# Transformer blocks with attention, gated linear attention and SwiGLU feed-forward layers

A Trainium2 kernel in Tile, and a series of changes to it. Each change is traced through the code, then its result is given.

The kernel streams 517 weight units of 128 by 1024 through five `stage` slots; `halves` splits a unit into a high part on ScalarE and a low part on VectorE, and TensorE multiplies the parts into PSUM banks. In a feed-forward layer `produce` takes one pair of gate and up units at a time, and `operand` keeps it `LAG` tiles ahead of the down projection. Side work sits in two queues: `unit` pops entries from the front of `b.bg`, and `after` places chores that `tick` counts down in blocks, one block for each `mmw` call on a 128 by 128 weight block. A `Norm` lets the matmuls run on unscaled inputs and supplies its row scale later through the chores `sums` and `end`. The framework derives semaphores and slots from the order in which instructions are traced, so a read is held only for writes traced before it.

## The inputs

The reference program's inputs, by name, type and shape:

~~~text
x: float32 [1, 256, 1024]
mem: float32 [1, 256, 1024]
ffn1_norm: float32 [2, 1024]
ffn1_w_gate: float32 [2, 1024, 2816]
ffn1_w_up: float32 [2, 1024, 2816]
ffn1_w_down: float32 [2, 2816, 1024]
mix_norm: float32 [2, 1024]
ev_w_in: float32 [1, 1024, 2304]
ev_conv_w: float32 [1, 3, 512]
ev_sinks: float32 [1, 8]
ev_w_out: float32 [1, 1024, 1024]
od_w_in: float32 [1, 1024, 2048]
od_w_out: float32 [1, 1024, 1024]
rel_bias: float32 [32, 8]
xa_norm: float32 [2, 1024]
xa_w_q: float32 [2, 1024, 512]
xa_w_kv: float32 [2, 1024, 1024]
xa_w_o: float32 [2, 512, 1024]
mem_norm: float32 [1024]
ffn2_norm: float32 [2, 1024]
ffn2_w_gate: float32 [2, 1024, 2816]
ffn2_w_up: float32 [2, 1024, 2816]
ffn2_w_down: float32 [2, 2816, 1024]
final_norm: float32 [1024]
p_2: float32 [1, 1, 256, 256]
ffn1_norm_2: float32 [1, 1024]
ffn1_w_in_2: float32 [1, 1024, 5632]
ffn1_w_out_2: float32 [1, 2816, 1024]
mix_norm_2: float32 [1, 1024]
w_in_2: float32 [1, 1024, 2576]
conv_w_2: float32 [1, 31, 512]
conv_b_2: float32 [1, 512]
conv_ln_g_2: float32 [1, 512]
conv_ln_b_2: float32 [1, 512]
gate_w_up_2: float32 [1, 16, 256]
gate_b_2: float32 [1, 256]
gla_norm_2: float32 [1, 512]
w_out_2: float32 [1, 1024, 1024]
ffn2_norm_2: float32 [1, 1024]
ffn2_w_in_2: float32 [1, 1024, 5632]
ffn2_w_out_2: float32 [1, 2816, 1024]
ple_norm_2: float32 [1, 1024]
ple_w_gate_2: float32 [1, 1024, 1024]
ple_w_proj_2: float32 [1, 256, 1024]
final_norm_2: float32 [1024]
~~~

## The kernel

This version passes the check below. Parts that the changes do not touch are left out, as marked.

~~~python
import math
from contextlib import ExitStack, contextmanager, nullcontext
import numpy as np
import concourse.bass as bass
import concourse.tile as tile
from concourse import mybir
from concourse._compat import with_exitstack
F32 = mybir.dt.float32
F32R = mybir.dt.float32r
U32 = mybir.dt.uint32
AF = mybir.ActivationFunctionType
ALU = mybir.AluOpType
AX = mybir.AxisListType
PSUM = bass.MemoryType.PSUM
DRAM = bass.MemoryType.DRAM
P = 128
T = 256
D = 1024
ND = D // P
DFF = 2816
NFF = DFF // P
UW = 1024
N_UNITS = 517
LAG = 3
HOLD, HOLD2, ASET = 0b11000, 0b100000, 0b10000
XS, XT = 8, (6, 5, 5, 4)
RATE, R_QK, R_V, R_R, R_O, NA = 5, 5, 9, 10, 5, 12
RAW_QK, RAW_V, RAW_R = False, True, True
CONV_AT, CONV_WAIT, CONV_SQ, CONV_RMS = 1, 0, 6, 6
GATE_AT, O_SUM, O_SPREAD = 12, 4, 6
DE1, DE2, DE3, PW = 3, 8, 5, 22
WARM, FIRST, LATE = 9, 36, 7
CUT = 256
EPS = 1e-6
NEG = -1e30
_PC = {}
# ... lines 37 to 47 left out
N_PC = _n
class Norm:
    def __init__(self, b, h2, finish):
        self.b, self.h2, self.finish = b, h2, finish
        self.f32 = None
        self.sq = [None, None]
        self.state = 0
        self.gap = 12
        self.waiting = []
    def __call__(self, k):
        return self.h2[:, k, :, :], self.f32 and self.f32[:, k, :]
    def close(self, wait=0, gap=None):
        gap = self.gap if gap is None else gap
        if self.state == 0:
            self.state = 1
            def sums():
                self._rt, spread = self.finish(self)
                self.state = 2
                def end():
                    self._rb = spread()
                    self.state = 3
                    for f in self.waiting:
                        f()
                self.b.after(gap, end)
            self.b.after(wait, sums)
    def then(self, f):
        self.close()
        if self.state == 3:
            f()
        else:
            self.waiting.append(f)
    @property
    def rt(self):
        self.close()
        while self.state < 2:
            self.b.hurry()
        return self._rt
    @property
    def rb(self):
        self.close()
        while self.state < 3:
            self.b.hurry()
        return self._rb
class Builder:
    def __init__(self, ctx, tc, wflat):
        self.ctx, self.tc, self.nc = ctx, tc, tc.nc
        self.wflat = wflat
        self.specs = []
        self.bg = []
        self.rate = 1
        self.chores = []
# ... lines 99 to 102 left out
        self.cpool = e(tc.tile_pool(name="cpool", bufs=1))
        self.stage = e(tc.tile_pool(name="stage", bufs=5))
        self.wpool = e(tc.tile_pool(name="wpool", bufs=7))
        self.work = e(tc.tile_pool(name="work", bufs=2))
        self.small = e(tc.tile_pool(name="small", bufs=4))
        self.psw = e(tc.tile_pool(name="psw", bufs=4, space=PSUM))
        self.psa = e(tc.tile_pool(name="psa", bufs=4, space=PSUM))
        self.dram = e(tc.tile_pool(name="dram", bufs=1, space=DRAM))
    def staged(self, spec):
        u = len(self.specs)
        self.specs.append(spec)
        st = self.stage.tile([P, UW], F32, tag="st", name="st")
        return st, self.wflat[u * P * UW:(u + 1) * P * UW].rearrange("(p c) -> p c", p=P)
    def halves(self, st, w, s):
        self.since += 1
        with self.tc.issue_after(self.square.ins) if self.square and ASET >> self.since & 1 else nullcontext():
            hi = self.nc.scalar.copy(w[0][:, s], st[:, s])
        ahead = self.last if HOLD >> self.since & 1 else self.spread if HOLD2 >> self.since & 1 else None
        with self.tc.issue_after(ahead.ins) if ahead else nullcontext():
            lo = self.nc.vector.tensor_tensor(w[1][:, s], st[:, s], w[0][:, s].bitcast(F32), op=ALU.subtract)
        return hi, lo
    def wtile(self):
        return tuple(self.wpool.tile([P, UW], F32R, tag=t, name=t) for t in ("whi", "wlo")) + (None,)
    def after(self, blocks, f):
        if blocks <= 0:
            f()
        else:
            self.chores.append([blocks, f])
    def hurry(self):
        self.chores.pop(0)[1]()
    def unit(self, *slabs, raw=False):
        st, src = self.staged(slabs)
        self.nc.sync.dma_start(st, src)
        if raw:
            self.run_bg(self.raw_rate)
            return None, None, st
        w = self.wtile()
        self.halves(st, w, slice(0, UW))
        self.run_bg()
        return w
    def first_units(self, specs, x, x_in, n, g, hold):
        st = [self.staged(spec) for spec in specs]
        w = [self.wtile() for _ in specs]
        part = [slice(c * UW // 4, (c + 1) * UW // 4) for c in range(4)]
        sync, act = self.nc.sync, self.nc.scalar
        behind = {}
        def then(f, *args):
            with ExitStack() as stack:
                for ins in behind.values():
                    stack.enter_context(self.tc.issue_after(ins))
                done = f(*args)
            behind.update((i.ins.engine, i.ins) for i in done)
        def load_x(p):
            return [sync.dma_start(x[:, 2 * p:2 * p + 2, :], x_in[:, 2 * p:2 * p + 2, :])]
        def load_w(queue, u, c):
            return [queue.dma_start(st[u][0][:, part[c]], st[u][1][:, part[c]])]
        def silu_table():
            t = self.small.tile([P, 8], F32, tag="v", name="table")
            return [act.activation(t[:, 0:1], self.ones[:, 0:1], AF.Silu)]
        for c in range(4):
            then(load_x, c)
            then(load_w, act, 0, c)
            then(load_w, sync, 1, c)
        then(silu_table)
        for c in range(4):
            then(self.norm_pair, n, c, x, g, False, ND)
            for u in range(2):
                then(self.halves, st[u][0], w[u], part[c])
            if c == 1:
                then(lambda: [self.nc.vector.memset(hold, 0.0)])
        def squares():
            for p in range(4):
                self.sq_pair(n, p, x, 0)
        self.bg[:0] = [squares]
        n.close(wait=FIRST, gap=8)
        return w
    def warm_up(self, n):
        bank = self.psa.tile([P, 512], F32, tag="abank", name="abank")
        for _ in range(n):
            self.nc.tensor.matmul(bank[:, 0:P], self.ones, self.ones, start=True, stop=True)
    def run_bg(self, n=None):
        for _ in range(min(n or self.rate, len(self.bg))):
            self.bg.pop(0)()
    def colspec(self, name, l, cols):
        return tuple((name, l, slice(k * P, (k + 1) * P), cols) for k in range(ND))
    def colunit(self, name, l, cols, raw=False):
        return self.unit(*self.colspec(name, l, cols), raw=raw)
    def rowunit(self, name, l, rows):
        return self.unit((name, l, rows, slice(0, D)))
    def blocks(self, order):
        for i in range(0, len(order), 8):
            u = self.unit(*order[i:i + 8])
            for c in range(len(order[i:i + 8])):
                yield u, c
    def vunit(self, name, l, u, c0, raw=False):
        return self.unit(raw=raw, *[(name, l, slice(k * P, (k + 1) * P), slice(c0, c0 + 512)) for k in (2 * u, 2 * u + 1)])
# ... lines 199 to 218 left out
    def tick(self, blocks=1):
        if self.chores:
            self.chores[0][0] -= blocks
            if self.chores[0][0] <= 0:
                self.hurry()
    def proj(self, units, h, kouter=False, pool=None):
        pool = pool or self.psw
        banks = []
        for i in range(0, len(units), 2):
            banks.append(pool.tile([P, 2, T], F32, tag="bank", name="bank"))
        order = [(c, k) for c in range(len(units)) for k in range(ND)]
        if kouter:
            order.sort(key=lambda ck: ck[1])
        for c, k in order:
            self.mm3(banks[c // 2][:, c % 2, :], units[c], k, h(k),
                     first=(k == 0 and c % 2 == 0), last=(k == ND - 1))
        return banks
    def projw(self, units, h, kouter=False):
# ... lines 237 to 239 left out
        if kouter:
            order.sort(key=lambda ck: ck[1])
        for c, k in order:
            if k == 0:
                banks[c] = self.psw.tile([P, 2, T], F32, tag="bank", name="bank")
            self.mmw(banks[c], units[c], k, h(k), first=(k == 0), last=(k == ND - 1))
            if k == ND - 1:
                if c % 2 == 0:
                    sums.append(self.work.tile([P, 2, T], F32, tag="sum", name="sum", bufs=4))
# ... lines 249 to 252 left out
    def vproj(self, name, l, c0, h, raw=False):
        banks = [self.psw.tile([P, 512], F32, tag="bank", name="bank") for _ in range(2)]
        mm = self.nc.tensor.matmul
        for u in range(ND // 2):
            hi, lo, w = self.vunit(name, l, u, c0, raw)
            order = [(kk, t) for kk in range(2) for t in range(2)]
            if u == ND // 2 - 1:
                order.sort(key=lambda kt: kt[1])
            for kk, t in order:
                k = 2 * u + kk
# ... lines 263 to 275 left out
    def values(self, v, banks, rt):
        self.nc.vector.tensor_scalar_mul(v[:, 0, :], banks[0], rt[:, 0:1])
        self.nc.scalar.mul(v[:, 1, :], banks[1], rt[:, 1:2])
    @contextmanager
    def acts(self, n):
        self.n_acts += 1
        with self.tc.tile_pool(name=f"act{self.n_acts}", bufs=n) as self.act:
            yield
    def split(self, src, name="a"):
        nc = self.nc
        a = self.act.tile([P, 2, T], F32R, tag="a2", name="a2")
        nc.scalar.copy(a[:, 0, :], src)
        nc.vector.tensor_tensor(a[:, 1, :], src, a[:, 0, :].bitcast(F32), op=ALU.subtract)
        return a, None
    def accumulate(self, parts, finish, tail=2):
        banks = [self.psa.tile([P, 2, T], F32, tag="abank", name="abank") for _ in range(4)]
# ... lines 292 to 303 left out
    def accumulatew(self, name, l, rows, operand, finish, late=None):
# ... lines 305 to 309 left out
        for i in range(n):
            a = operand(i)
            if banks is None:
                banks = [self.psa.tile([P, 2, T], F32, tag="abank", name="abank") for _ in range(4)]
# ... lines 314 to 318 left out
        for d in range(4, ND):
            bank = self.psw.tile([P, 2, T], F32, tag="bank", name="bank")
# ... lines 321 to 325 left out
    def norm_begin(self, finish=None):
        h2 = self.hpool.tile([P, ND, 2, T], F32R, tag="h2", name="h2")
        return Norm(self, h2, finish or self.norm_end)
    def norm_tile(self, n, d, x, g, vector=6):
# ... lines 330 to 338 left out
        return hi, self.last
    def norm_pair(self, n, p, x, g, squares=True, vector=6):
        for d in (2 * p, 2 * p + 1):
            done = self.norm_tile(n, d, x, g, vector)
        if squares:
            self.sq_pair(n, p, x, 0)
        return done
    def sq_pair(self, n, p, x, which, g2=None):
        nc = self.nc
        if p == 0:
            n.sq[which] = dst = self.work.tile([P, 2, T], F32, tag="sqa", name="sqa")
        else:
            dst = self.work.tile([P, 2, T], F32, tag="sq", name="sq")
        if g2 is None:
            self.square = nc.scalar.activation(dst, x[:, 2 * p:2 * p + 2, :], AF.Square)
        else:
            for e in range(2):
                d = 2 * p + e
                self.square = nc.scalar.activation(dst[:, e, :], x[:, d, :], AF.Square, scale=g2[:, d:d + 1])
        acc = n.sq[which]
        if p:
            nc.vector.tensor_tensor(acc, acc, dst, op=ALU.add)
        if p == 3:
            nc.vector.tensor_tensor(acc[:, 0, :], acc[:, 0, :], acc[:, 1, :], op=ALU.add)
    def sq_tile(self, n, d, x):
# ... lines 364 to 367 left out
        dst = self.work.tile([P, 2, T], F32, tag="sq", name="sq")[:, 0, :]
        self.square = nc.scalar.activation(dst, x[:, d, :], AF.Square)
        nc.vector.tensor_tensor(acc[:, 0, :], acc[:, 0, :], dst, op=ALU.add)
    def sumsq(self, n, which=0):
        a = n.sq[which][:, 0, :]
        return self.colsum([[a[:, t * P:(t + 1) * P]] for t in range(2)], 2)
    def colsum(self, srcs, ncol):
        ps = self.psw.tile([P, 512], F32, tag="bank", name="bank")
        for c, lst in enumerate(srcs):
            for i, s in enumerate(lst):
                self.nc.tensor.matmul(ps[:, c:c + 1], s, self.ones[:, 0:1], start=(c == 0 and i == 0),
                                      stop=(i == len(lst) - 1), skip_group_check=True)
        return ps[:, 0:ncol]
    def rsqrt(self, ss, n, scale, extra=None):
        nc = self.nc
        v = self.small.tile([P, 8], F32, tag="v", name="v")[:, 0:n]
        r = self.small.tile([P, 8], F32, tag="r", name="r")[:, 0:n]
        if extra is None:
            nc.vector.tensor_scalar(v, ss, scale, EPS, op0=ALU.mult, op1=ALU.add)
        else:
            nc.vector.scalar_tensor_tensor(v, ss, scale, extra, op0=ALU.mult, op1=ALU.mult)
            nc.vector.tensor_scalar_add(v, v, EPS)
        self.mark = nc.gpsimd.tensor_tensor(r, v, self.mhalf[:, 0:n], op=ALU.pow)
        return r
    def diags(self, col, n, act=False):
        dg = []
        for i in range(n):
            d = self.small.tile([P, P], F32, tag="dg", name="dg")
# ... lines 396 to 401 left out
    def bcast(self, dg):
        ps = self.psw.tile([P, 512], F32, tag="bank", name="bank")
        for i, d in enumerate(dg):
            self.nc.tensor.matmul(ps[:, i * P:(i + 1) * P], self.ones, d, start=True, stop=True)
        return ps[:, 0:len(dg) * P]
    def bcast_sb(self, dg, pool=None, tag="rb"):
        ps = self.bcast(dg)
        rb = (pool or self.work).tile([P, T], F32, tag=tag, name=tag)
        self.nc.vector.tensor_copy(rb, ps)
        return rb
    def norm_end(self, n):
        rt = self.rsqrt(self.sumsq(n), 2, 1.0 / D)
        dg = self.diags(rt, 2)
        return rt, lambda: self.bcast_sb(dg)
    def rb2(self, n, w=2):
        return n.rb.unsqueeze(1).to_broadcast([P, w, T])
    def ffn(self, n, *args, **kw):
        with self.acts(NFF):
            self.swiglu(n, *args, **kw)
    def swiglu(self, n, gate, up, down, finish, first=None, late=None):
# ... lines 422 to 425 left out
        def act(j, gu):
            nc.vector.tensor_tensor(gu, gu, self.rb2(n), op=ALU.mult)
            sg = self.work.tile([P, T], F32, tag="sg", name="sg")
            nc.scalar.activation(sg, gu[:, 0, :], AF.Silu)
            a = self.work.tile([P, T], F32, tag="a", name="a")
            nc.vector.tensor_tensor(a, sg, gu[:, 1, :], op=ALU.mult)
            acts[j] = self.split(a)
        def produce():
            j = nxt[0]
            nxt[0] = j + 1
            specs = [self.colspec(m, l, slice(c + j * P, c + (j + 1) * P)) for m, l, c in (gate, up)]
            us = first(specs) if first and j == 0 else [self.unit(*sp) for sp in specs]
            s = self.projw(us, n, kouter=(j == 0))[0]
            n.then(lambda: pending.append((j, s)))
            for _ in range(min(2, len(pending))):
                act(*pending.pop(0))
        def operand(j):
            while nxt[0] < min(j + 1 + LAG, NFF):
                produce()
            while acts[j] is None:
                n.rb
                act(*pending.pop(0))
            return acts[j]
        self.accumulatew(*down, [slice(j * P, (j + 1) * P) for j in range(NFF)], operand, finish, late)
    def softmax_block(self, heads, score, tb, s, sink=None):
# ... lines 451 to 454 left out
        mx = self.small.tile([P, 4, 2], F32, tag="mx", name="mx")
        den = self.small.tile([P, 4, 2], F32, tag="den", name="den")
        for i, h in enumerate(heads):
            ps = self.psa.tile([P, 512], F32, tag="abank", name="abank")
# ... lines 459 to 463 left out
        nm = self.small.tile([P, 4, 2], F32, tag="nm", name="nm")
        if sink is not None:
            sk = sink[:, h0:h0 + nh].unsqueeze(2).to_broadcast([P, nh, 2])
            nc.vector.tensor_tensor(mx, mx, sk, op=ALU.max)
            es = self.small.tile([P, 4, 2], F32, tag="es", name="es")
# ... lines 469 to 481 left out
    def transpose_probs(self, pool, s):
        nc = self.nc
        pt0 = pool.tile([P, 2, T], F32, tag="pt0", name="pt0", bufs=4)
        pt1 = pool.tile([P, 2, P], F32, tag="pt1", name="pt1", bufs=4)
        for i in range(2):
            ps = self.psw.tile([P, 512], F32, tag="bank", name="bank")
# ... lines 488 to 492 left out
    def bias_tile(self, pool, which, g):
        tb = pool.tile([P, 4, T], F32, tag="tb", name="tb")
        f = self.fdram[which]
        src = bass.AP(tensor=f.tensor, offset=f.offset + 4 * g * 384, ap=[[1, P], [384, 4], [1, T]])
        self.nc.gpsimd.dma_start(tb, src)
        return tb
def _permuted_heads(base):
    idx = []
    for t in range(4):
        idx.append(np.concatenate([np.arange(64) + base + t * 64, np.arange(64) + base + (4 + t) * 64]))
    return idx
@with_exitstack
def two_block_kernel(ctx: ExitStack, tc: tile.TileContext, x_in, mem_in, p_in, params, sinks, table, onehot,
                     gate_up, last_gain, consts, wflat, out):
    nc = tc.nc
    b = Builder(ctx, tc, wflat)
    cp = b.cpool
    b.hpool = ctx.enter_context(tc.tile_pool(name="hpool", bufs=1))
    x = cp.tile([P, ND, T], F32, tag="x", name="x")
    g0 = cp.tile([P, ND], F32, tag="g0", name="g0")
    nc.scalar.dma_start(g0, params[:, _PC["ffn1_norm0"]:_PC["ffn1_norm0"] + ND])
    pc = cp.tile([P, N_PC], F32, tag="pc", name="pc")
    cst = cp.tile([P, 3 * P], F32, tag="cst", name="cst")
    b.ident = cst[:, 0:P]
    b.ones = cp.tile([P, P], F32, tag="ones", name="ones")
    nc.vector.memset(b.ones, 1.0)
    b.mhalf = cp.tile([P, 48], F32, tag="mhalf", name="mhalf")
    nc.vector.memset(b.mhalf, -0.5)
    b.warm_up(WARM)
    def gain(name, n=8):
        c = _PC[name]
        return pc[:, c:c + n]
    def mid(name, l):
        return gain(f"{name}{l}")
    def updater(n, g):
        def f(p, bank):
            xs = x[:, 2 * p:2 * p + 2, :]
            nc.vector.tensor_tensor(xs, bank, xs, op=ALU.add)
            b.norm_pair(n, p, x, g)
        return f
# ... lines 533 to 542 left out
    def double_end(n):
        r1 = b.rsqrt(b.sumsq(n), 2, 1.0 / D)
        dg1 = b.diags(r1, 2)
        dg = []
        def squares():
            for p in range(4):
                b.sq_pair(n, p, x, 1, gain("final_norm"))
        def second():
            r1q = b.small.tile([P, 2], F32, tag="r1q", name="r1q")
            nc.vector.tensor_tensor(r1q, r1, r1, op=ALU.mult)
            r2 = b.rsqrt(b.sumsq(n, 1), 2, 1.0 / D, extra=r1q)
            rt = b.small.tile([P, 2], F32, tag="r12", name="r12")
            nc.vector.tensor_tensor(rt, r1, r2, op=ALU.mult)
            dg.extend(b.diags(rt, 2))
        b.after(DE1, squares)
        b.after(DE2, second)
        def spread():
            rb = b.bcast_sb(dg)
            rb1 = b.bcast_sb(dg1, cp, "rb1")
            g = gain("final_norm")
            b.bg += [lambda: None] * 8
            b.bg += [lambda d=d: nc.vector.scalar_tensor_tensor(x[:, d, :], x[:, d, :], g[:, d:d + 1], rb1,
                                                                op0=ALU.mult, op1=ALU.mult) for d in range(ND)]
            return rb
        return None, spread
    sk = cp.tile([P, 8], F32, tag="sk", name="sk")
    b.fdram = []
    n = b.norm_begin()
    with tc.tile_pool(name="mpool", bufs=1) as mp:
        def mem_end(n):
            rt = cp.tile([P, 2], F32, tag="mrt", name="mrt")
            nc.vector.tensor_copy(rt, b.rsqrt(b.sumsq(n), 2, 1.0 / D))
            dg = b.diags(rt, 2)
            return rt, lambda: b.bcast_sb(dg, cp, "mrb")
        memn = Norm(b, mp.tile([P, ND, 2, T], F32R, tag="m2", name="m2"), mem_end)
        def early(kvp):
            tbl = kvp.tile([33, P], F32, tag="tbl", name="tbl")[:, 0:8]
            oh = kvp.tile([33, 768], F32, tag="oh", name="oh")
            mem = kvp.tile([P, ND, T], F32, tag="mem", name="mem")
            def loads():
                for dst, src in ((tbl, table), (oh, onehot), (sk, sinks.partition_broadcast(P))):
                    nc.gpsimd.dma_start(dst, src)
            def load_mem():
                for p in range(4):
                    nc.sync.dma_start(mem[:, 2 * p:2 * p + 2, :], mem_in[:, 2 * p:2 * p + 2, :])
            def by_distance(i):
                ps = b.psw.tile([P, 512], F32, tag="bank", name="bank")
                nc.tensor.matmul(ps[0:8, 0:384], tbl, oh[:, i * 384:(i + 1) * 384], start=True, stop=True)
                fs = kvp.tile([8, 384], F32, tag="fs", name="fs")
                nc.vector.tensor_copy(fs, ps[0:8, 0:384])
                fd = b.dram.tile([8, 384], F32, tag=f"fd{i}", name="fd")
                nc.gpsimd.dma_start(fd, fs)
                b.fdram.append(fd)
            def constants():
                nc.gpsimd.dma_start(cst, consts)
                nc.gpsimd.dma_start(pc, params)
            skip = [lambda: None]
            b.bg += [constants, load_mem, loads] + skip * 14
            b.bg += [f for i in range(2) for f in [lambda i=i: by_distance(i)] + skip * 4]
            b.bg += [f for p in range(4) for f in [lambda p=p: b.norm_pair(memn, p, mem, gain("mem_norm"))] + skip]
            b.bg.append(lambda: memn.close(8, 20))
        def xattn(l, n, n2):
            with b.acts(4), tc.tile_pool(name=f"xp{l}", bufs=1) as xp:
                k = xp.tile([P, 4, T], F32, tag="k", name="k")
# ... lines 607 to 611 left out
                q = xp.tile([P, 4, T], F32, tag="q", name="q")
# ... lines 613 to 616 left out
                nm = xp.tile([P, 4, 2], F32, tag="nm", name="nm")
                den = xp.tile([P, 4, 2], F32, tag="den", name="den")
                pr = []
                def scores(h):
                    ps = b.psa.tile([P, 2, T], F32, tag="abank", name="abank")
# ... lines 622 to 624 left out
                    e = xp.tile([P, 2, T], F32, tag=f"e{h}", name="e")
# ... lines 626 to 632 left out
                v = xp.tile([P, 2, 512], F32, tag="v", name="v")
                pts = []
                def turn(h):
                    ps = b.psa.tile([P, 2, T], F32, tag="abank", name="abank")
                    for kb in range(2):
                        for t in range(2):
                            nc.tensor.transpose(ps[:, kb, t * P:(t + 1) * P], pr[h][:, t, kb * P:(kb + 1) * P], b.ident)
                    pts.append(xp.tile([P, 2, T], F32, tag=f"pt{h}", name="pt"))
                    nc.scalar.copy(pts[h], ps)
                b.after(XS, lambda: [scores(h) for h in range(4)])
                for h in range(4):
                    b.after(XT[h], lambda h=h: turn(h))
                b.values(v, b.vproj("xa_w_kv", l, 512, memn), memn.rt)
                ops = []
                for hs in ((0, 1), (2, 3)):
                    po = [b.psw.tile([P, 2, T], F32, tag="bank", name="bank") for _ in hs]
# ... lines 649 to 652 left out
                    for bank in po:
                        ops.append(b.split(bank[:, 0, :]))
                b.accumulatew("xa_w_o", l, [slice(h * P, (h + 1) * P) for h in range(4)], lambda h: ops[h],
                              updaterw(n2, mid("ffn2_norm", l)))
        def even(n, n2):
            with b.acts(8), tc.tile_pool(name="ev", bufs=1) as ep:
# ... lines 659 to 663 left out
                kv = ep.tile([P, 2, T], F32, tag="kv", name="kv")
                q = ep.tile([P, 4, T], F32, tag="q", name="q")
                n.then(lambda bank=bank: nc.vector.tensor_tensor(kv, bank, b.rb2(n), op=ALU.mult))
                for i in (0, 2):
                    bank = b.projw([b.colunit("ev_w_in", 0, qcols[i + e]) for e in range(2)], n)[0]
                    nc.vector.scalar_tensor_tensor(q[:, i:i + 2, :], bank, 0.125, b.rb2(n), op0=ALU.mult, op1=ALU.mult)
                v = ep.tile([P, 2, P], F32, tag="v", name="v")
                ps = b.psw.tile([P, 512], F32, tag="bank", name="bank")
# ... lines 672 to 674 left out
                def probs():
                    return ep.tile([P, 4, 384], F32, tag="s", name="s", bufs=2)
                def score(h, ps):
                    r = slice(64 * (h // 4), 64 * (h // 4) + 64)
                    nc.tensor.matmul(ps[:, 0:P], q[r, h % 4, 0:P], kv[r, 0, 0:P], start=True, stop=True)
                    nc.tensor.matmul(ps[:, P:384], q[r, h % 4, P:T], kv[r, 0, :], start=True, stop=True)
                ys = []
                def conv_tile(i):
# ... lines 683 to 685 left out
                    vp = ep.tile([P, T + 2], F32, tag="vp", name="vp", bufs=2)
                    nc.vector.memset(vp[:, 0:2], 0.0)
                    nc.vector.tensor_tensor(vp[:, 2:T + 2], t[:, 0, :], t[:, 1, :], op=ALU.mult)
                    y = b.work.tile([P, T], F32, tag="a", name="y")
# ... lines 690 to 694 left out
                    bt = b.work.tile([P, T], F32, tag="sg", name="bt")
# ... lines 696 to 699 left out
                def pv(g, s):
                    r = slice(64 * g, 64 * g + 64)
                    for m in range(2):
                        if m not in po:
                            po[m] = b.psw.tile([P, 2, T], F32, tag="bank", name="bank")
# ... lines 705 to 728 left out
        def odd(n, n2):
            with b.acts(8), tc.tile_pool(name="od", bufs=1) as op:
                tb = b.bias_tile(op, 1, 0)
                k = op.tile([P, 4, T], F32, tag="k", name="k")
                q = op.tile([P, 8, T], F32, tag="q", name="q")
                v = op.tile([P, 2, 512], F32, tag="v", name="v")
                s = [op.tile([P, 4, 384], F32, tag=f"s{i}", name="s") for i in range(2)]
                for i in range(2):
                    us = [b.colunit("od_w_in", 0, slice(D + c * P, D + (c + 1) * P)) for c in (2 * i, 2 * i + 1)]
                    bank = b.projw(us, n, kouter=(i == 0))[0]
                    n.then(lambda i=i, bank=bank: nc.vector.tensor_tensor(k[:, 2 * i:2 * i + 2, :], bank, b.rb2(n),
                                                                          op=ALU.mult))
                def qproj(i):
                    us = [b.colunit("od_w_in", 0, slice(c * P, (c + 1) * P)) for c in (2 * i, 2 * i + 1)]
                    bank = b.projw(us, n)[0]
                    nc.vector.scalar_tensor_tensor(q[:, 2 * i:2 * i + 2, :], bank, P ** -0.5, b.rb2(n),
                                                   op0=ALU.mult, op1=ALU.mult)
                def score(h, ps):
                    nc.tensor.matmul(ps[:, 0:P], q[:, h, 0:P], k[:, h // 2, 0:P], start=True, stop=True)
                    nc.tensor.matmul(ps[:, P:384], q[:, h, P:T], k[:, h // 2, :], start=True, stop=True)
# ... lines 749 to 756 left out
                def turn(g):
                    turned.append(b.transpose_probs(op, s[g // 2][:, 2 * (g % 2):2 * (g % 2) + 2, :]))
                b.after(12, lambda: turn(0))
                b.after(6, lambda: turn(1))
                b.values(v, b.vproj("od_w_in", 0, D + 512, n), n.rt)
                ys = []
                for gs in ((0, 1), (2, 3)):
                    po = [b.psw.tile([P, 2, T], F32, tag="bank", name="bank") for _ in gs]
# ... lines 765 to 773 left out
                    for bank in po:
                        for e in range(2):
                            ys.append(b.split(bank[:, e, :]))
                b.accumulatew("od_w_out", 0, [slice(i * P, (i + 1) * P) for i in range(8)], lambda i: ys[i],
                              updaterw(n2, mid("xa_norm", 1)))
        for l in range(2):
            n2 = b.norm_begin()
            with tc.tile_pool(name=f"early{l}", bufs=1) as kvp:
                first = None
                if l == 0:
                    def first(specs):
                        w = b.first_units(specs, x, x_in, n, g0, pc[:, 0:8])
                        early(kvp)
                        return w
                b.ffn(n, ("ffn1_w_gate", l, 0), ("ffn1_w_up", l, 0), ("ffn1_w_down", l),
# ... lines 789 to 796 left out
            else:
                gg = cp.tile([P, 8], F32, tag="gg", name="gg")
# ... lines 799 to 805 left out
    def token_end(n):
        return b.rsqrt(b.sumsq(n), 2, 1.0 / D), lambda: None
    n2 = b.norm_begin()
    b.ffn(n, ("ffn1_w_in_2", 0, 0), ("ffn1_w_in_2", 0, DFF), ("ffn1_w_out_2", 0),
          updaterw(n2, gain("mix_norm_2"), 0.5))
    n, n2 = n2, b.norm_begin()
    _gla_mixer(b, n, n2, gain, x, gate_up, cst, updater)
    n, n2 = n2, b.norm_begin(token_end)
    pk, pu = [], []
    def embedding():
        pin = b.work.tile([P, 2, T], F32, tag="sum", name="pin", bufs=4)
        nc.gpsimd.dma_start(pin, p_in)
        for k in range(2):
            a = b.work.tile([P, 2, T], F32R, tag="sum", name="pk", bufs=4)
# ... lines 820 to 826 left out
    with tc.tile_pool(name="ple", bufs=1) as pp:
        gf = pp.tile([P, D], F32, tag="gf", name="gf")
        nc.gpsimd.dma_start(gf, last_gain.partition_broadcast(P))
        mm = nc.tensor.matmul
        def products(bank, t, h, w, c, first, last):
            s = slice(t * P, (t + 1) * P)
            ah, al = h[0][:, 0, s], h[0][:, 1, s]
            mm(bank, ah, w[0][:, c], start=first, stop=False)
            mm(bank, ah, w[1][:, c], start=False, stop=False)
            mm(bank, al, w[0][:, c], start=False, stop=last)
            b.tick(2)
        pe = [[b.psa.tile([P, 512], F32, tag="abank", name="abank") for _ in range(2)] for _ in range(2)]
# ... lines 839 to 843 left out
        xt = pp.tile([P, 2, D], F32, tag="xt", name="xt")
        for i in range(2):
            for t in range(2):
                ps = b.psw.tile([P, 4, P], F32, tag="bank", name="bank")
# ... lines 848 to 852 left out
        ss = pp.tile([P, 2, 4], F32, tag="ss", name="ss")
        nc.gpsimd.memset(ss, EPS)
        y = pp.tile([P, 2, D], F32, tag="y", name="y")
        pieces = [0, 0]
        def embed(t, c, bank, behind=None):
            w = c.stop - c.start
            gt = pp.tile([P, 512], F32, tag="gt", name="gt", bufs=3)[:, 0:w]
# ... lines 860 to 865 left out
            pieces[t] += 1
            return lambda: nc.scalar.activation(gt, xt[:, t, c], AF.Square, scale=D ** -0.5,
                                                accum_out=ss[:, t, piece:piece + 1])
        def write(t):
            total = b.small.tile([P, 8], F32, tag="v", name="total")[:, 0:1]
            nc.vector.tensor_reduce(total, ss[:, t, 0:pieces[t] + 1], axis=AX.X, op=ALU.add)
            rt = b.small.tile([P, 8], F32, tag="r", name="rt")[:, 0:1]
            nc.gpsimd.tensor_tensor(rt, total, b.mhalf[:, 0:1], op=ALU.pow)
            half = [slice(0, 512), slice(512, D)]
            if t:
# ... lines 876 to 879 left out
            nc.vector.scalar_tensor_tensor(y[:, t, half[1]], xt[:, t, half[1]], rt, gf[:, half[1]],
                                           op0=ALU.mult, op1=ALU.mult)
            nc.sync.dma_start(out[t * P:(t + 1) * P, half[1]], y[:, t, half[1]])
        for t, bank in enumerate(b.vproj("ple_w_gate_2", 0, 0, n)):
            embed(t, slice(0, 512), bank)()
            nc.vector.tensor_tensor(y[:, t, 0:512], xt[:, t, 0:512], gf[:, 0:512], op=ALU.mult)
        us = [b.vunit("ple_w_gate_2", 0, u, 512) for u in range(ND // 2)]
        squares = None
        for t, c0, c1 in ((0, 0, 512), (1, 0, CUT), (1, CUT, 512)):
            bank = b.psw.tile([P, 512], F32, tag="bank", name="bank")[:, 0:c1 - c0]
            for k in range(ND):
                c = (k % 2) * 512
                products(bank, t, n(k), us[k // 2], slice(c + c0, c + c1), k == 0, k == ND - 1)
            squares = embed(t, slice(512 + c0, 512 + c1), bank, squares)
            if t == 0:
                squares()
                squares = None
            elif c0 == 0:
                write(0)
        squares()
        write(1)
    assert len(b.specs) == N_UNITS and not b.bg, (len(b.specs), len(b.bg))
    return b.specs
def _gla_mixer(b, n, n2, gain, x, gate_up, cst, updater):
    nc, tc = b.nc, b.tc
    NT = 31
    with b.acts(8), tc.tile_pool(name="gla", bufs=1) as gp:
        mlow = cst[:, P:2 * P].bitcast(U32)
        mup = cst[:, 2 * P:3 * P].bitcast(U32)
        gup = gp.tile([16, T], F32, tag="gup", name="gup")
        nc.gpsimd.dma_start(gup, gate_up)
        sc = gp.tile([P, 4, 2, P], F32, tag="sc", name="sc")
        nc.gpsimd.memset(sc, 0.0)
        reset = gp.tile([P, 8, 64], F32, tag="reset", name="reset")
        nc.gpsimd.memset(reset, 1.0)
        nc.gpsimd.memset(reset[:, :, 0:1], 0.0)
        n.f32 = gp.tile([P, ND, T], F32, tag="h32", name="h32")
        def cu(c, raw=False):
            return b.colunit("w_in_2", 0, slice(c, c + P), raw)
        glu = gp.tile([P, 4, T + NT - 1], F32, tag="glu", name="glu")
        nc.gpsimd.memset(glu[:, :, 0:NT - 1], 0.0)
        yc = gp.tile([P, 4, T], F32, tag="yc", name="yc")
        cw = gain("conv_w_2", 4 * NT)
        cb = gain("conv_b_2", 4)
        def conv_in(i, bank):
            t = b.work.tile([P, 2, T], F32, tag="sum", bufs=4, name="gu")
            nc.vector.tensor_tensor(t, bank, b.rb2(n), op=ALU.mult)
            sg = b.work.tile([P, T], F32, tag="sg", name="sg")
            nc.scalar.activation(sg, t[:, 1, :], AF.Sigmoid)
            nc.vector.tensor_tensor(glu[:, i, NT - 1:], t[:, 0, :], sg, op=ALU.mult)
            b.bg += [lambda j=j: tap(i, j) for j in range(NT - NA)]
            if i % 2:
                b.bg += [lambda j=j: tap2(i - 1, j) for j in range(NT - NA, NT)]
        def tap2(i, j):
            t = gp.tile([P, 2, T], F32, tag="tap", name="tap", bufs=2)
            for e in range(2):
                nc.scalar.mul(t[:, e, :], glu[:, i + e, j:j + T], cw[:, 4 * j + i + e:4 * j + i + e + 1])
            nc.vector.tensor_tensor(yc[:, i:i + 2, :], yc[:, i:i + 2, :], t, op=ALU.add)
        def tap(i, j):
            if j == 0:
                nc.scalar.activation(yc[:, i, :], glu[:, i, 0:T], AF.Identity, scale=cw[:, i:i + 1],
                                     bias=cb[:, i:i + 1])
            else:
                nc.vector.scalar_tensor_tensor(yc[:, i, :], glu[:, i, j:j + T], cw[:, 4 * j + i:4 * j + i + 1],
                                               yc[:, i, :], op0=ALU.mult, op1=ALU.add)
        b.rate = RATE
        for i in range(4):
            bank = b.proj([cu(o + i * P) for o in (0, 512)], n, kouter=(i == 0))[0]
            n.then(lambda i=i, bank=bank: conv_in(i, bank))
        for d in range(ND):
            nc.scalar.mul(n.f32[:, d, :], x[:, d, :], gain("mix_norm_2")[:, d:d + 1])
        b.rate = b.raw_rate = R_QK
        ug = b.unit(*[("w_in_2", 0, slice(k * P, (k + 1) * P), (2560, 16)) for k in range(ND)])
        bank = b.psw.tile([P, 2, T], F32, tag="bank", name="bank")
        for k in range(ND):
            b.mm3(bank[:, 0, :], ug, k, n(k), first=(k == 0), last=(k == ND - 1))
        glr = gp.tile([16, T], F32, tag="glr", name="glr")
        nc.vector.tensor_tensor(glr, bank[0:16, 0, :], n.rb[0:16, :], op=ALU.mult)
        epos = gp.tile([P, 2, T], F32, tag="epos", name="epos")
        eneg = gp.tile([P, 2, T], F32, tag="eneg", name="eneg")
        eend = []
        def decay():
            zb = b.psw.tile([P, 2, T], F32, tag="bank", name="bank")
            for t in range(2):
                nc.tensor.matmul(zb[:, t, :], gup[:, t * P:(t + 1) * P], glr, start=True, stop=True)
            z = gp.tile([P, 2, T], F32, tag="t2", name="z")
# ... lines 966 to 968 left out
            az = gp.tile([P, 2, T], F32, tag="t1", name="az")
# ... lines 970 to 973 left out
            cum = gp.tile([P, 8, 64], F32, tag="t3", name="cum")
# ... lines 975 to 977 left out
            dl = gp.tile([P, 8, 64], F32, tag="t1", name="dl")
# ... lines 979 to 982 left out
            eend.append(gp.tile([P, 2, T], F32, tag="t2", name="eend"))
            nc.scalar.activation(eend[0].rearrange(fl), dl.rearrange("p c t -> p (c t)"), AF.Exp, scale=1.0 / 16)
        b.after(GATE_AT, decay)
        q = b.work.tile([P, 2, T], F32, tag="sum", bufs=4, name="q")
        k = b.work.tile([P, 2, T], F32, tag="sum", bufs=4, name="k")
# ... lines 988 to 992 left out
        for name, a, e in (("qd", q, epos), ("qu", q, eneg), ("kd", k, eneg), ("ku", k, epos), ("ke", k, eend[0])):
            prods[name] = gp.tile([P, 2, T], F32, tag=name, name=name)
# ... lines 995 to 997 left out
        v = gp.tile([P, 2, 512], F32, tag="v", name="v")
# ... lines 999 to 1001 left out
        def output_gate(i):
            bank = b.proj([cu(2048 + (2 * i + e) * P, RAW_R) for e in range(2)], n)[0]
            rr = b.work.tile([P, 2, T], F32, tag="sum", bufs=4, name="gu")
            nc.vector.tensor_tensor(rr, bank, b.rb2(n), op=ALU.mult)
            sr.append(gp.tile([P, 2, T], F32, tag=("kd", "ke")[i], name="sr"))
            nc.scalar.activation(sr[i], rr, AF.Silu)
        def scores(h):
            r = slice(64 * (h % 2), 64 * (h % 2) + 64)
            ps = b.psa.tile([P, 2, 2, P], F32, tag="abank", name="abank")
# ... lines 1011 to 1019 left out
        kt = gp.tile([P, 2, 2, P], F32, tag="t1", name="kt")
        ps = b.psw.tile([P, 2, 2, P], F32, tag="bank", name="bank")
# ... lines 1022 to 1025 left out
        st = gp.tile([P, 3, 2, P], F32, tag="state", name="state")
        for c in range(3):
            r = slice(64 * (c % 2), 64 * (c % 2) + 64)
            ps = b.psw.tile([P, 2, P], F32, tag="bank", name="bank")
# ... lines 1030 to 1041 left out
        def conv_norm():
            lg, lb = gain("conv_ln_g_2", 4), gain("conv_ln_b_2", 4)
            sq = [gp.tile([P, 2, T], F32, tag=tag, name="sq") for tag in ("qd", "eneg")]
            sq = [a[:, e, :] for a in sq for e in range(2)]
            def centre():
                total = b.psw.tile([P, 512], F32, tag="bank", name="bank")[:, 0:T]
# ... lines 1048 to 1054 left out
            def variance():
                sums = b.colsum([[a[:, t * P:(t + 1) * P] for a in sq] for t in range(2)], 2)
                dg = b.diags(b.rsqrt(sums, 2, 1.0 / 512), 2)
                b.after(CONV_RMS, lambda: scale(dg))
            def scale(dg):
                rb = b.bcast(dg)
                for i in range(4):
                    nc.vector.tensor_tensor(yc[:, i, :], yc[:, i, :], rb, op=ALU.mult)
                    nc.scalar.activation(yc[:, i, :], yc[:, i, :], AF.Silu, scale=lg[:, i:i + 1], bias=lb[:, i:i + 1])
                    ys[i] = b.split(yc[:, i, :])
            b.after(CONV_WAIT, centre)
        ys = [None] * 8
        ot = [gp.tile([P, 2, T], F32, tag=tag, name="ot") for tag in ("qu", "ku")]
        ot = [o[:, e, :] for o in ot for e in range(2)]
        osq = [gp.tile([P, 2, T], F32, tag=tag, name="osq") for tag in ("t2", "t3")]
        osq = [o[:, e, :] for o in osq for e in range(2)]
        for h in range(4):
            r = slice(64 * (h % 2), 64 * (h % 2) + 64)
            ps = b.psa.tile([P, T], F32, tag="abank", name="abank")
# ... lines 1074 to 1083 left out
        def o_norm():
            sums = b.colsum([[osq[h][:, t * P:(t + 1) * P]] for h in range(4) for t in range(2)], 8)
            rt = b.rsqrt(sums, 8, 1.0 / P)
            b.after(O_SPREAD, lambda: o_scale(rt))
        def o_scale(rt):
            for i in range(2):
                ps = b.bcast(b.diags(rt[:, 4 * i:4 * i + 4], 4, act=True))
                for e in range(2):
                    h = 2 * i + e
                    nc.vector.tensor_tensor(ot[h], ot[h], ps[:, e * T:(e + 1) * T], op=ALU.mult)
# ... lines 1094 to 1101 left out
        def part(j, i):
            def f():
                b.rate = R_O
                w = b.rowunit("w_out_2", 0, slice(i * P, (i + 1) * P))
                if j == CONV_AT:
                    b.run_bg(len(b.bg))
                    conv_norm()
                while ys[i] is None:
# ... lines 1110 to 1115 left out
def _constants():
# ... lines 1117 to 1119 left out
    up = same & (i[None, :] < i[:, None])
    consts = np.concatenate([np.eye(P), low, up], axis=1).astype(np.float32)
    u = np.arange(384)
    dist = u - 127
# ... lines 1124 to 1128 left out
    for w, ok in enumerate(((dist >= 0) & (dist < 128), dist >= 0)):
        row = np.where(ok, bucket, 32)
        onehot[row, w, u] = 1.0
    return consts, onehot.reshape(33, 768)
def _pack(inputs, specs):
    flat = np.zeros((N_UNITS, P, UW), np.float32)
    for view, slabs in zip(flat, specs):
        c = 0
        for name, l, rows, cols in slabs:
# ... lines 1138 to 1147 left out
def kernel(**inputs):
# ... lines 1149 to 1151 left out
    def featmajor(a):
        return np.ascontiguousarray(a.reshape(T, -1, P).transpose(2, 1, 0))
    def cols(a):
        return a.reshape(-1, P).T
    params = np.zeros((P, N_PC), np.float32)
    def put(name, a):
        params[:, _PC[name]:_PC[name] + a.shape[1]] = a
    for name in ("ffn1_norm", "mix_norm", "xa_norm", "ffn2_norm"):
        for l in range(2):
# ... lines 1161 to 1163 left out
    for name in ("ffn1_norm_2", "mix_norm_2", "ffn2_norm_2", "ple_norm_2", "ev_conv_w", "conv_w_2", "conv_b_2",
                 "conv_ln_g_2", "conv_ln_b_2", "gate_b_2", "gla_norm_2"):
        put(name, cols(inputs[name][0]))
    consts, onehot = _constants()
    table = np.full((33, 8), NEG, np.float32)
    table[:32] = inputs["rel_bias"]
    arrays = {
        "x_in": featmajor(inputs["x"][0]),
        "mem_in": featmajor(inputs["mem"][0]),
        "p_in": featmajor(inputs["p_2"][0, 0]),
        "params": params,
        "sinks": np.ascontiguousarray(inputs["ev_sinks"][0]),
        "table": table,
        "onehot": onehot,
        "gate_up": np.ascontiguousarray(inputs["gate_w_up_2"][0]),
        "last_gain": np.ascontiguousarray(inputs["final_norm_2"]),
        "consts": consts,
    }
    nc = _bacc.Bacc("TRN2", target_bir_lowering=False, num_devices=1)
    args = [nc.dram_tensor(k, a.shape, mybir.dt.from_np(a.dtype), kind="ExternalInput").ap()
            for k, a in arrays.items()]
    args.append(nc.dram_tensor("wflat", (N_UNITS * P * UW,), F32, kind="ExternalInput").ap())
    args.append(nc.dram_tensor("out_0_dram", (T, D), F32, kind="ExternalOutput").ap())
    with tile.TileContext(nc) as tc:
        specs = two_block_kernel(tc, *args)
    arrays["wflat"] = _pack(inputs, specs)
    r = _run(nc, [arrays], core_ids=[0])
    return r.results[0]["out_0_dram"][None]
~~~

## The check

Each version is built for the chip and then run in the instruction-level simulator with its race detector on. The run must end, and the outputs must be finite and agree with the reference within bounds. A version can fail by a data race (a PSUM bank conflict among them), a semaphore race, a deadlock, NaN or inf, wrong values, a read of memory that it has not written, or a refusal by the build. The simulator fills memory that was never written with NaN and refuses most reads of bytes that still belong to an earlier tile. Tile gives a tile its slot at its first write; tiles of one tag take their slots in the order in which the code first writes them, while other ready work may be reordered; a deadlock over slots is found when the kernel is built.

## Change 1, to the kernel above

~~~diff
--- before.py
+++ after.py
@@ -168,8 +168,6 @@
             then(self.norm_pair, n, c, x, g, False, ND)
             for u in range(2):
                 then(self.halves, st[u][0], w[u], part[c])
-            if c == 1:
-                then(lambda: [self.nc.vector.memset(hold, 0.0)])
         def squares():
             for p in range(4):
                 self.sq_pair(n, p, x, 0)
~~~

The change drops the VectorE memset that zeroed `hold`, the slice `pc[:, 0:8]`, after the second quarter in `first_units`, and leaves the parameter in place. Two things are to be checked: whether the `params` DMA in `constants` writes every column of `pc` before any `gain` slice is read, and whether the `behind` chain in `then` still gives VectorE an acyclic order without the memset.

`constants` issues `nc.gpsimd.dma_start(pc, params)` on whole tensors: `pc` is `[P, N_PC]`, and the host builds `params` as `np.zeros((P, N_PC), np.float32)`. That one DMA writes columns 0 to 7 with all the others. It is entry 2 of `b.bg`, behind `squares`. The first norm takes its gain from `g0`, which has its own DMA. The memory norm reads `gain("mem_norm")` from entry 29 on. The down projection's `finish` needs `operand(0)`, whose four `produce` calls pop six entries. Every reader of `pc` is therefore traced after its write and is held for it.

`then` opens `issue_after` on the instructions stored in `behind` and only then calls `f`, so each such edge runs from a new instruction to one already traced. After the second quarter the VectorE entry is now the `lo` returned by `halves` for `u` equal to 1, and the third `norm_pair` queues behind it. No edge points forward, so the order is acyclic. `first_units` uses `hold` nowhere else.

Verdict: it passes the check.

Result: the version passed the check.

## Change 2, on top of change 1

~~~diff
--- before.py
+++ after.py
@@ -140,7 +140,7 @@
         self.halves(st, w, slice(0, UW))
         self.run_bg()
         return w
-    def first_units(self, specs, x, x_in, n, g, hold):
+    def first_units(self, specs, x, x_in, n, g):
         st = [self.staged(spec) for spec in specs]
         w = [self.wtile() for _ in specs]
         part = [slice(c * UW // 4, (c + 1) * UW // 4) for c in range(4)]
@@ -580,9 +580,8 @@
             def loads():
                 for dst, src in ((tbl, table), (oh, onehot), (sk, sinks.partition_broadcast(P))):
                     nc.gpsimd.dma_start(dst, src)
-            def load_mem():
-                for p in range(4):
-                    nc.sync.dma_start(mem[:, 2 * p:2 * p + 2, :], mem_in[:, 2 * p:2 * p + 2, :])
+            def load_mem(p):
+                nc.sync.dma_start(mem[:, 2 * p:2 * p + 2, :], mem_in[:, 2 * p:2 * p + 2, :])
             def by_distance(i):
                 ps = b.psw.tile([P, 512], F32, tag="bank", name="bank")
                 nc.tensor.matmul(ps[0:8, 0:384], tbl, oh[:, i * 384:(i + 1) * 384], start=True, stop=True)
@@ -595,7 +594,9 @@
                 nc.gpsimd.dma_start(cst, consts)
                 nc.gpsimd.dma_start(pc, params)
             skip = [lambda: None]
-            b.bg += [constants, load_mem, loads] + skip * 14
+            b.bg += [constants] + skip + [loads] + skip
+            b.bg += [f for p in range(4) for f in [lambda p=p: load_mem(p)] + skip]
+            b.bg += skip * 6
             b.bg += [f for i in range(2) for f in [lambda i=i: by_distance(i)] + skip * 4]
             b.bg += [f for p in range(4) for f in [lambda p=p: b.norm_pair(memn, p, mem, gain("mem_norm"))] + skip]
             b.bg.append(lambda: memn.close(8, 20))
@@ -780,7 +781,7 @@
                 first = None
                 if l == 0:
                     def first(specs):
-                        w = b.first_units(specs, x, x_in, n, g0, pc[:, 0:8])
+                        w = b.first_units(specs, x, x_in, n, g0)
                         early(kvp)
                         return w
                 b.ffn(n, ("ffn1_w_gate", l, 0), ("ffn1_w_up", l, 0), ("ffn1_w_down", l),
~~~

The change removes the unused `hold` parameter, issues `loads` before the `mem` loads, and splits `load_mem` into four spaced entries of `b.bg`. Two things are to be checked: whether each `load_mem(p)` is traced before the `norm_pair` that reads that part of `mem`, and whether every entry that touches a `kvp` tile is popped before the pool `early0` closes.

Counted from the front of `b.bg`, `squares` is entry 1, `constants` 2 and `loads` 4, and the four `load_mem(p)` are 6, 8, 10 and 12. The two `by_distance` entries are 20 and 25, and the `norm_pair` entries for `memn` are 30, 32, 34 and 36. `lambda p=p` fixes each part, and `load_mem(p)` fills `mem[:, 2 * p:2 * p + 2, :]`, the two tiles that pair `p` handles. `run_bg` pops from the front, so each part is written 24 entries before it is read. `tbl` and `oh` are loaded 16 entries before the first `by_distance`.

The last entry, `memn.close(8, 20)`, is number 38. `self.rate` is 1, so each `unit` call pops one entry. In `produce`, tile 0 goes through `first`, and tiles 1 to 21 call `unit` 2 × 21 = 42 times, all inside `b.ffn` and so inside the `with` block of `early0`. The 38 entries are used up before the pool closes. The definition and the call of `first_units` both lose `hold`, so their arguments match.

Verdict: it passes the check.

Result: the version passed the check.

## Change 3, on top of change 2

~~~diff
--- before.py
+++ after.py
@@ -171,7 +171,7 @@
         def squares():
             for p in range(4):
                 self.sq_pair(n, p, x, 0)
-        self.bg[:0] = [squares]
+        self.bg[:0] = [lambda: None, lambda: None, squares]
         n.close(wait=FIRST, gap=8)
         return w
     def warm_up(self, n):
~~~

The change puts two empty entries ahead of `squares` in `b.bg`, so `squares` and everything queued behind it are traced two entries later. Two things are to be checked: whether `squares` fills `n.sq[0]` before the chore set by `n.close(wait=FIRST, gap=8)` calls `sumsq`, and whether `constants` is still traced before `diags` first needs `b.ident` from `cst`.

`n.close(wait=FIRST, gap=8)` puts `sums` at the head of `chores` with a count of 36. A pair of units gives 2 × 8 = 16 blocks in `projw`. Pair 0 comes from `first_units`, which pops nothing; pair 1 pops two entries and ends at block 32; pair 2 calls `unit` twice before its matmuls, and its fourth block is number 36. Four entries have then been popped: two empty ones, `squares` and `constants`. `squares` is the third, so `sq_pair` has set `n.sq[0]` and traced its additions before `sumsq` takes `n.sq[which][:, 0, :]`.

`constants` is the fourth pop, made by the second `unit` of pair 2, before any block of that pair. The `cst` DMA is therefore traced ahead of the `diags` call in `norm_end`, and the read of `b.ident` is held until it lands.

The later entries move back by two: the last `norm_pair` on `mem` becomes entry 38 and `memn.close` entry 40. Pairs 1 to 21 supply 42 pops inside `early0`, so all of them run while `mem` exists.

Verdict: it passes the check.

Result: the version passed the check.

## Change 4, on top of change 2

~~~diff
--- before.py
+++ after.py
@@ -171,7 +171,7 @@
         def squares():
             for p in range(4):
                 self.sq_pair(n, p, x, 0)
-        self.bg[:0] = [squares]
+        self.bg[:0] = [lambda: None, lambda: None, squares]
         n.close(wait=FIRST, gap=8)
         return w
     def warm_up(self, n):
@@ -591,10 +591,10 @@
                 nc.gpsimd.dma_start(fd, fs)
                 b.fdram.append(fd)
             def constants():
-                nc.gpsimd.dma_start(cst, consts)
-                nc.gpsimd.dma_start(pc, params)
+                nc.sync.dma_start(cst, consts)
+                nc.sync.dma_start(pc, params)
             skip = [lambda: None]
-            b.bg += [constants] + skip + [loads] + skip
+            b.bg += skip + [constants, loads] + skip
             b.bg += [f for p in range(4) for f in [lambda p=p: load_mem(p)] + skip]
             b.bg += skip * 6
             b.bg += [f for i in range(2) for f in [lambda i=i: by_distance(i)] + skip * 4]
~~~

The change puts two empty entries ahead of `squares` in `b.bg`, moves the loads of `cst` and `pc` to the sync queue, and places `constants` one further entry back. Two things are to be checked: whether `squares` is traced before the `FIRST` chore has `sumsq` read `n.sq[0]`, and whether `constants` is traced before that chore's `diags` needs `b.ident` from `cst`.

`b.bg` now begins with two empty entries, `squares`, a skip, `constants`, `loads`. The chore `sums` is due at block 36. Pair 0 runs 16 blocks and pops nothing, since it comes through `first_units`. Pair 1 pops both empty entries and ends at block 32. Pair 2 pops `squares` and the skip in its two `unit` calls, and then starts its matmuls. `squares` is the third pop, so `n.sq[0]` exists when `sumsq` reads it.

The fourth block of pair 2 is number 36, and `tick` calls `hurry` there. `norm_end` runs `sumsq`, `rsqrt` and then `diags`, which reads `b.ident`, that is `cst[:, 0:P]`. Four entries have been popped and `constants` is the fifth; it is traced only by the first `unit` of pair 3. At `diags` no write of `cst` has been traced, so the read has nothing to wait for, and the later DMA is ordered behind it. The diagonals are built from an identity that has not yet been loaded. On a chip the row scales would be built from whatever bytes those addresses held.

Verdict: it reads memory that it has not written, or goes out of bounds.

Result: the version read memory that it had not written, or went out of bounds.

~~~text
RuntimeError: Attempt to read data for sbuf tensor cst_85 (id: 9) accessed memory that's uninitialized
~~~
